# A change to a kernel

A Trainium2 kernel in raw Bass. Each change is traced through the code before it is run; then its result is given, and at the end why.

## The inputs

From the reference program:

~~~python
D_MODEL = 2048
BATCH = 1
SEQ = 256
DEPTH = 1
DEC_BATCH = 8
DEC_SEQ = 8
PAST_LEN = 256
PAGE_SIZE = 128
N_HEADS = 16
HEAD_DIM = D_MODEL // N_HEADS
KV_HEADS = 4
Q_PER_KV = N_HEADS // KV_HEADS
IDX_HEADS = 16
IDX_DIM = 64
TOPK_MAX = 256
Q_BLOCK = 64
N_BUCKETS = 32
MAX_DISTANCE = 128
HG_EXPAND = 128
HG_HEADS = D_MODEL // HG_EXPAND
HG_DK = HG_EXPAND
HG_DV = D_MODEL // HG_HEADS
HG_CHUNK = 32
MEM_LEN = 256
X_HEADS = 4
X_HEAD_DIM = D_MODEL // X_HEADS
D_FF = 11 * D_MODEL // 4
CONV_W = 3
EPS = 1e-6
A_WIDTH = N_HEADS * HEAD_DIM
KV_WIDTH = KV_HEADS * HEAD_DIM
B_WIDTH = HG_HEADS * HG_DV
HG_KWIDTH = HG_HEADS * HG_DK
MERGE_WIDTH = A_WIDTH
MIX_SIZES = (A_WIDTH, KV_WIDTH, KV_WIDTH, IDX_HEADS * IDX_DIM, IDX_HEADS, IDX_DIM,
             HG_KWIDTH, HG_KWIDTH, B_WIDTH, B_WIDTH, MERGE_WIDTH, MERGE_WIDTH)
MIX_WIDTH = sum(MIX_SIZES)
kernel_name = 'hybrid_dsa_hgrn2_memxattn_convffn_step'
~~~

The reference program's inputs, by name, type and shape:

~~~text
x_prompt: float32 [1, 256, 2048]
x_sample: float32 [8, 8, 2048]
mem_prompt: float32 [1, 256, 2048]
cache_k: float32 [1, 20, 128, 4, 128]
cache_v: float32 [1, 20, 128, 4, 128]
cache_idx_k: float32 [1, 20, 128, 64]
cache_mem_k: float32 [1, 8, 256, 4, 512]
cache_mem_v: float32 [1, 8, 256, 4, 512]
state_hgrn: float32 [1, 8, 16, 128, 128]
state_conv: float32 [1, 8, 2, 5632]
page_table: int32 [8, 2]
rel_bias: float32 [32, 16]
hg_lb: float32 [2, 2048]
g_pre_mix: float32 [1, 2048]
w_in: float32 [1, 2048, 16464]
hg_norm: float32 [1, 2048]
w_out: float32 [1, 2048, 2048]
g_post_mix: float32 [1, 2048]
g_pre_x: float32 [1, 2048]
g_mem: float32 [1, 2048]
w_xq: float32 [1, 2048, 2048]
w_xk: float32 [1, 2048, 2048]
w_xv: float32 [1, 2048, 2048]
w_xo: float32 [1, 2048, 2048]
g_post_x: float32 [1, 2048]
g_pre_ffn: float32 [1, 2048]
w_up: float32 [1, 2048, 11264]
conv_w: float32 [1, 3, 5632]
conv_b: float32 [1, 5632]
w_down: float32 [1, 5632, 2048]
g_post_ffn: float32 [1, 2048]
~~~

## The kernel

This version passes the check below. Parts that the changes do not touch are left out, as marked.

~~~python
import math
from contextlib import ExitStack
import numpy as np
import concourse.bass as bass
from concourse import mybir
FP32 = mybir.dt.float32
FP32R = mybir.dt.float32r
I32 = mybir.dt.int32
ALU = mybir.AluOpType
ACT = mybir.ActivationFunctionType
AX = mybir.AxisListType
P = 128
D = 2048
KD = D // P
SEQ = 256
DB, DT = 8, 8
NS = DB * DT
T = SEQ + NS
MEM = 256
# ... lines 20 to 23 left out
KVH, QPK, H = 4, 4, 16
IDX = 64
# ... lines 26 to 36 left out
ARENA = 53184 - R * KD * P - KD * T
# ... lines 38 to 49 left out
def parameter_rows(A):
    vec = [(0, 16 * i, A[n]) for i, n in enumerate(("g_pre_mix", "hg_norm", "g_post_mix", "g_pre_x", "g_mem",
# ... lines 52 to 57 left out
for _name, _cols in (("ident", 128), ("ones", 128), ("level", 6 * 32), ("blocks", 128), ("room", 960), ("causal", 512),
# ... lines 59 to 63 left out
def shape_constants():
# ... lines 65 to 69 left out
    put("ident", np.eye(P))
# ... lines 71 to 75 left out
    for i, l in enumerate(FINE):
# ... lines 77 to 118 left out
def hybrid_layer(nc, A, O, const_dram):
    ctx = ExitStack()
    with ctx:
        def sem(name):
            return ctx.enter_context(nc.semaphore(name))
# ... lines 124 to 129 left out
        arena = ctx.enter_context(nc.sbuf_tensor("arena", [P, ARENA], FP32))
# ... lines 131 to 136 left out
        top = [0]
        def take(*shape):
            n = int(np.prod(shape))
            a = arena[:, top[0]:top[0] + n]
# ... lines 141 to 154 left out
        def bank(i, n=1):
            return psum[:, 512 * i:512 * (i + n)]
        consts = take(NCONST)
        def const(name, rows=P):
            o, n = CONST[name]
            return consts[0:rows, o:o + n]
        ident, ones = const("ident"), const("ones")
# ... lines 162 to 176 left out
        dist_sb = arena[:, SQ_AT + 64:SQ_AT + 64 + NDIST]
        rel_sb = arena[:, SQ_AT + 64 + NDIST:SQ_AT + 64 + NDIST + H]
# ... lines 179 to 182 left out
        MIX = top[0]
        x_raw = arena[:, MIX + 1024:MIX + 1024 + KD * T].rearrange("p (k t) -> p k t", t=T)
        kT = take(KVH, T)
        vN = take(3, 512)
        sel_p = take(2, SEQ)
        sel_s = take(T)
        key_out = take(3, 512)
        ik_out = take(3, IDX)
# ... lines 191 to 196 stand in the diff
        w_ik_lo = alias("w_index_low", arena_at + 4 * C0, KD, 80)
        w_ik_hi = alias("w_index_high", arena_at + 4 * top[0], KD, 80)
        top[0] += KD * 80
        ik_dup = arena[:, C0:C0 + DB * NPG * 2 * IDX].rearrange("p (n o d) -> p n o d", n=DB * NPG, o=2)
        score = take(2, SEQ)
        relu_s = take(2, L_S)
        assert top[0] <= SPLIT_AT
        top[0] = C0 + 2 * KD * 80
# ... lines 205 to 207 left out
        ik_page = key_out.rearrange("p a b -> p (a b)")[:, 0:DB * NPG * IDX].rearrange("p (n d) -> p n d", n=DB * NPG)
        top[0] = X_AT
        ikd = take(T)
# ... lines 211 to 222 left out
        top[0] = C0
# ... lines 224 to 226 left out
        M_HI = SPLIT_AT + KD * (T - MEM)
        m_hi = alias("m_high", arena_at + 4 * M_HI, KD, MEM)
        top[0] = X_AT
# ... lines 230 to 237 left out
        top[0] = CONST["causal"][0]
        ktp = take(KVH, PAST)
# ... lines 240 to 242 left out
        top[0] = BASE
# ... lines 244 to 247 left out
        top[0] = MIX
# ... lines 249 to 274 left out
        top[0] = CONST["causal"][0]
# ... lines 276 to 280 left out
        top[0] = BASE
        qx = take(KD, T)
        top[0] = MIX + KD * T
# ... lines 284 to 287 left out
        top[0] = CONST["level"][0]
        kxT = take(3, XH, MEM)
        px = take(2, MEM)
        smx2 = take(10, 4)
        assert top[0] <= NCONST
        top[0] = MIX
# ... lines 294 to 297 left out
        kx_slot.append(arena[:, SPLIT_AT + KD * T:SPLIT_AT + KD * T + 2 * D].rearrange("p (m d) -> p m d", m=2))
        top[0] = SPLIT_AT
        pxm = take(2, 4, 2 * P)
        pp = take(2, XH, MEM)
        ppT = take(2, 2 * SEQ)
        assert top[0] <= SPLIT_AT + KD * T
        top[0] = BASE
        yT = take(FT, T)
        top[0] = BASE + 3 * D
        conv_rows = take(FF)
        assert top[0] <= BASE + FT * T
        top[0] = CONST["level"][0]
# ... lines 310 to 314 left out
        top[0] = BASE + FT * T
# ... lines 316 to 329 left out
        top[0] = BASE
        x_sample = take(D)[0:NS]
        y_part = take(4, 512)[0:NS]
        x_prompt = arena[:, X_AT:X_AT + 2 * D].rearrange("p (m d) -> p m d", m=2)
# ... lines 334 to 338 left out
        S = {n: sem(n) for n in """
            xT_saved xT_back rows_loaded0 rows_loaded1 rows_loaded2 rows_loaded3 ident_loaded xh_saved const_loaded
            par_loaded pages_loaded extra_loaded ikpage_loaded rel_loaded slab_used bank_free act_step dve_step
            small_in small_out sumsq_done setup_mm setup_evac x_T x_evac rows_act h_ready m_T m_evac x_read ik_evac
            idx_zero iw_evac idx_mm idx_free page_T page_evac dup_ready iqs_ready sidx_mm sidx_relu sidx_sum selected
            out_T out_evac out_sent memo_sent bias_stored bias_loaded bm_ready s_mm s_read s_max s_exp s_prob p_T
# ... lines 345 to 353 left out
        N = type("Semaphores", (), S)
# ... lines 355 to 362 left out
        V_ITEM = [(1, 64), (2, 64), (3, 48), (4, 32), (1, 80), (2, 80), (3, 64), (1, 96)]
# ... lines 364 to 370 left out
        B_IQ, B_K, B_V, B_QQ, B_MEM = 0, 8, 12, 16, 32
# ... lines 372 to 382 left out
        FREE = -2
        Y_CUT, Y_PARTS = 6, (1, 2, 4, 5)
        OUT_BANKS = (3, 4, 5, 6, 7, 0)
        OUT_UNITS = [(q, m) for q in range(3) for m in range(3)] + [(3, 2), (3, 0), (3, 1)]
        OUT_DVE = [u for u, (q, m) in enumerate(OUT_UNITS) if m < 2]
        OUT_ACT = [u for u, (q, m) in enumerate(OUT_UNITS) if m == 2]
        ATT_S = float(P) ** -0.5
        X_S = float(512) ** -0.5
# ... lines 391 to 402 stand in the diff
        mem_v = A["cache_mem_v"][0].rearrange("b (m p) h d -> b p m (h d)", p=P)
        hg_in = A["state_hgrn"][0].rearrange("b h c v -> h c b v")
        hg_out_s = O["new_hgrn_sample"][0].rearrange("b h c v -> h c b v")
        hg_out_p = O["new_hgrn_prompt"][0, 0]
        iq_cols = iq_s.rearrange("p b (j t) -> p b j t", t=DT)
        row_of_token = ident.rearrange("p (i h t) -> p h i t", h=4, t=DT)[:, 0:2]
        ROWS_AT, TURN_AT = [H + 2 * b + 1 for b in range(DB)], [H + 2 * b + 2 for b in range(DB)]
        def two_back(it, per, g):
# ... lines 411 to 413 left out
        def _(sp):
            for m, (_, rows) in enumerate(TOK):
                sp.dma_start(x_rows[0:rows, m, :], x_rows_of[m]).then_inc(rows_loaded[m], 16)
            for g, r0, src in parameter_rows(A)[8:]:
                sp.dma_start(par_rows[r0:r0 + src.shape[0], g, :], src).then_inc(N.par_loaded, 16)
            def slab(s, j, src):
                sp.wait_ge(N.slab_used, s - (R - 1))
                sp.dma_start(ring[:, j], src).then_inc(slab_ready[j], 16)
# ... lines 422 to 434 left out
            stretch(B_QQ, 16, w_in, O_Q)
# ... lines 436 to 442 left out
            with sp.Fori(0, NHG // 2) as it:
                for e in range(2):
                    for g, col in enumerate((O_HF, O_HQ, O_HI, O_HG, O_GA, O_GB)):
# ... lines 446 to 457 left out
            def kx_load(i, src):
                slot, _ = kx_item(i)
                sp.dma_start(kx_slot[slot], src).then_inc(kx_loaded[slot], 16)
# ... lines 461 to 473 left out
            for b in (0, 2, 1, 3, 4, 5, 6, 7):
# ... lines 475 to 480 left out
                slot, _ = V_ITEM[b]
# ... lines 482 to 500 left out
            for q in range(4):
                c = slice(q * 512, (q + 1) * 512)
                sp.wait_ge(N.xo_edve, 2 * q + 2)
                sp.dma_start(O["y_prompt"][0].rearrange("(m p) d -> p m d", p=P)[:, :, c], x_prompt[:, :, c])\
# ... lines 505 to 507 left out
        def _(pe):
            mm, tr = nc.tensor.matmul, nc.tensor.transpose
# ... lines 510 to 529 left out
            def by_chunks(s0, tiles, lo, hi_ready, lo_ready, b0=0):
# ... lines 531 to 547 left out
                if b0 == 0:
                    pe.wait_ge(N.bank_free, s0 + FREE)
# ... lines 550 to 569 left out
            def project_split(s0, tiles, lo, split, count):
# ... lines 571 to 576 left out
                with pe.Fori(1, tiles // R) as it:
                    for j in range(R):
                        pe.wait_ge(N.bank_free, it * R + s0 + j + FREE - 1)
                        three_products(j, it * R + s0 - B_SPLIT + j + 1, lo, split, count).then_inc(N.slab_used, 1)
            def rows_T(m):
                rows = TOK[m][1]
                pe.wait_ge(rows_loaded[m], 16)
                for q in range(4):
# ... lines 585 to 587 left out
                    for c in range(4):
                        f = 4 * q + c
                        last = tr(bank(2 + i % 6)[:, c * rows:(c + 1) * rows], x_rows[0:rows, m, f * P:(f + 1) * P],
                                  ident[0:rows, 0:rows])
# ... lines 592 to 597 left out
            for g, rows in enumerate(PAR_ROWS):
                last = tr(bank(0)[:, g * P:g * P + rows], par_rows[0:rows, g, :], ident[0:rows, 0:rows])
            last.then_inc(N.setup_mm, 1)
            def roots():
                pe.wait_ge(N.x_evac, 12)
                pe.wait_ge(N.small_in, 3)
                for m, (t0, rows) in enumerate(TOK):
                    last = mm(bank(7)[:, t0:t0 + rows], ones[0:rows], diag[0:rows, m, 0:rows], start=True, stop=True)
# ... lines 606 to 615 left out
            def tile(n):
                if n < R:
                    pe.wait_ge(N.x_evac, 11 + n)
                else:
                    pe.wait_ge(N.bank_free, n - 1 + FREE)
# ... lines 621 to 623 left out
            def memory_T(groups):
                pe.wait_ge(N.rows_act, KD + 2)
                for g in groups:
                    if g >= 4:
                        pe.wait_ge(N.m_evac, g - 3)
                    for c in range(2):
                        for m in range(2):
                            at, f = (2 * c + m) * P, 2 * g + c
                            last = tr(bank(3 + g % 4)[:, at:at + P], m_rows[:, m, f * P:(f + 1) * P], ident)
# ... lines 633 to 641 left out
            def index_weights():
                pe.wait_ge(N.ik_evac, 3)
                pe.wait_ge(N.setup_evac, 2)
                for m in range(2):
                    tr(bank(7)[:, m * H:(m + 1) * H], iwT[0:H, m * P:(m + 1) * P], ident[0:H, 0:H])
                mm(bank(7)[:, 64:64 + NS], const("heads_of", H), iwT[0:H, SEQ:T], start=True, stop=True)\
                    .then_inc(N.setup_mm, 1)
            def index_scores(n):
# ... lines 650 to 654 left out
                for hp in range(2):
                    rows = slice(64 * hp, 64 * hp + 64)
                    last = mm(bank(2 + 2 * (n % 2) + hp)[:, 0:kk], iqT[rows, j, qt * P:(qt + 1) * P], ikd[rows, 0:kk],
                              start=True, stop=True)
                last.then_inc(N.idx_mm, 1)
            def values_T(j):
                pe.wait_ge(N.bank_free, B_V + j + 1 + FREE)
# ... lines 662 to 665 left out
                for m, (t0, rows) in enumerate(TOK):
                    last = tr(bank(7)[0:rows, m * P:(m + 1) * P], vT[:, j, t0:t0 + rows], ident)
                last.then_inc(N.v_T, 1)
            def index_pages():
                pe.wait_ge(N.idx_free, 16)
                pe.wait_ge(N.dup_ready, 1)
                for i in range(4):
                    for q in range(4):
                        last = tr(bank(2 + i)[:, q * P:(q + 1) * P], ik_dup[:, 4 * i + q].rearrange("p a d -> p (a d)"),
                                  ident)
                    last.then_inc(N.page_T, 1)
            def sample_scores(b):
                pe.wait_ge(N.page_evac, 5)
                pe.wait_ge(N.iqs_ready, 2)
                if b >= 2:
                    pe.wait_ge(N.sidx_relu, b - 1)
                else:
                    pe.wait_ge(N.v_evac, KVH)
                mm(bank(6 + b % 2)[:, 0:L_S], iq_s[:, b], ik_all[:, b], start=True, stop=True).then_inc(N.sidx_mm, 1)
            def sample_sum(b):
# ... lines 686 to 699 stand in the diff
                    pe.wait_ge(N.rel_loaded, 16)
                    pe.wait_ge(N.const_loaded, 16)
                    mm(bank(7)[0:H, 0:NDIST], rel_sb[0:NB, :], const("dist", NB), start=True, stop=True)\
                        .then_inc(N.setup_mm, 1)
            memory_T(range(4))
            index_keys()
            memory_T(range(4, 8))
            for n in range(B_K, B_MEM):
# ... lines 708 to 710 left out
                if B_V + 1 <= n <= B_V + KVH:
                    values_T(n - B_V - 1)
# ... lines 713 to 715 left out
                if n == B_QQ + 1:
                    index_pages()
                if n == B_QQ + 2:
                    sample_scores(0)
                    sample_scores(1)
                if B_QQ + 3 <= n <= B_QQ + 8:
                    sample_sum(n - B_QQ - 3)
                    sample_scores(n - B_QQ - 1)
# ... lines 724 to 731 stand in the diff
                lo = w_lo[:, j].rearrange("p k n -> p (k n)").rearrange("p (k n) -> p k n", n=512)
                if j == 0:
                    pe.wait_ge(N.bank_free, B_MEM + n + FREE)
                if n < R:
                    pe.wait_ge(N.side_low, n + 2)
                pe.wait_ge(N.slab_hi, B_MEM - B_SPLIT + n + 1)
                for k in range(R):
                    for m in (m_hi, m_lo):
# ... lines 740 to 748 left out
            def scores(u):
                if u >= 2:
                    pe.wait_ge(N.s_read, u - 1)
                b, kv = bank(2 + u % 2), kT[:, u // QPK]
                mm(b[:, 0:P], zq[:, u, 0:P], kv[:, 0:P], start=True, stop=True)
                mm(b[:, P:3 * P], zq[:, u, P:SEQ], kv[:, 0:SEQ], start=True, stop=True).then_inc(N.s_mm, 1)
            def prob_T(u):
# ... lines 756 to 758 left out
                for i in range(3):
                    last = tr(bank(4 + u % 2)[:, i * P:(i + 1) * P], prob[:, u % 2, i * P:(i + 1) * P], ident)
                last.then_inc(N.p_T, 1)
            def weigh(u):
# ... lines 763 to 765 left out
                o, c = bank(6 + u % 2), slice(u // QPK * P, (u // QPK + 1) * P)
                mm(o[:, 0:SEQ], vN[:, 0, c], probT[:, u % 2, 0:SEQ], start=True, stop=False)
                mm(o[:, P:SEQ], vN[:, 1, c], probT[:, u % 2, SEQ:384], start=False, stop=True).then_inc(N.pv_mm, 1)
            def page_T(b):
# ... lines 770 to 773 left out
                for i in range(2):
                    for hh in range(2):
                        for pg in range(NPG):
                            h = 2 * i + hh
                            last = tr(bank(2 + i)[:, (2 * hh + pg) * P:(2 * hh + pg + 1) * P],
                                      k_page[:, b % 2, pg, h * P:(h + 1) * P], ident)
                    last.then_inc(N.kt_T, 1)
            def sample_attention(b):
# ... lines 782 to 788 left out
                for h in range(KVH):
                    q4 = q_b[:, b % 2, 4 * h:4 * h + 4, :].rearrange("p g t -> p (g t)")
                    mm(s[32 * h:32 * h + 32, 0:PAST], q4, ktp[:, h, :], start=False, stop=False, skip_group_check=True)
                    last = mm(s[32 * h:32 * h + 32, PAST:T], q4, kT[:, h, SEQ:T], start=False, stop=True,
                              skip_group_check=True)
                last.then_inc(N.s_mm, 1)
            def sample_T(b):
                pe.wait_ge(N.s_prob, H + b + 1)
                pe.wait_ge(N.p_evac, H + b)
                for i in range(2):
                    tr(bank(5)[:, i * P:(i + 1) * P], prob[:, b % 2, i * P:(i + 1) * P], ident)
                tr(bank(5)[0:NS, 2 * P:3 * P], prob[:, b % 2, PAST:T], ident).then_inc(N.p_T, 1)
            def sample_weigh(b):
# ... lines 802 to 805 left out
                for pg in range(NPG):
                    for h in range(KVH):
                        mm(bank(6)[32 * h:32 * h + 32, 0:P], probT[:, b % 2, pg * P + 32 * h:pg * P + 32 * h + 32],
                           v_page[:, b % 2, pg, h * P:(h + 1) * P], start=pg == 0, stop=False, skip_group_check=True)
                for h in range(KVH):
                    last = mm(bank(6)[32 * h:32 * h + 32, 0:P], probT[0:NS, b % 2, 2 * P + 32 * h:2 * P + 32 * h + 32],
                              vN[0:NS, 2, h * P:(h + 1) * P], start=False, stop=True, skip_group_check=True)
                last.then_inc(N.pv_mm, 1)
            def sample_turn(b):
                pe.wait_ge(N.o_rows, b + 1)
                pe.wait_ge(N.o_evac, H + b)
                tr(bank(7)[:, 0:P], o_rows, ident).then_inc(N.pv_mm, 1)
# ... lines 818 to 849 left out
            def head(it, e, last_head=False):
                k1 = it * 2 + e + 1
                def tile(g):
                    n = 6 * e + g
                    pe.wait_ge(N.bank_free, it * 12 + B_HG + n + FREE - 1)
# ... lines 855 to 871 left out
                def fine_levels(out, count, groups):
                    for i in range(count):
                        kk, qq = (lev[:, FINE[i]], levq[:, FINE[i]]) if FINE[i] < LV else (f_k, hq)
                        for x in groups:
                            g, c = 32 * (x % 4), slice(32 * x, 32 * x + 32)
# ... lines 877 to 883 left out
                pe.wait_ge(N.bank_free, it * 12 + B_HG + 6 * e + 3 + FREE)
                for m, (t0, rows) in enumerate(TOK):
                    last = tr(bank(7)[0:rows, m * P:(m + 1) * P], vf[:, t0:t0 + rows], ident)
# ... lines 887 to 889 left out
                for b in range(2):
                    for g, l, at, w in ((0, 6, 224, 64), (1, 6, 224, 64), (2, 5, 192, 32), (0, 5, 192, 32)):
                        s0 = b * P + 32 * g
                        t0 = b * P + 64 if l == 6 else s0 + 32
                        mm(bank(2 + b)[32 * g:32 * g + 32, at:at + w], lev[:, l, s0:s0 + 32], levq[:, l, t0:t0 + w],
# ... lines 895 to 898 left out
                pe.wait_ge(N.v_evac, KVH + k1)
                for m, (t0, rows) in enumerate(TOK):
                    last = tr(bank(7)[0:rows, m * P:(m + 1) * P], ke[:, t0:t0 + rows], ident)
                last.then_inc(N.ke_T, 1)
                project_one(5)
                def states():
# ... lines 905 to 908 left out
                    for i in range(2):
                        r = slice(32 * i, 32 * i + 32)
# ... lines 911 to 949 left out
            def first_tiles(s0, i, in_hi, tiles):
# ... lines 951 to 959 left out
                pe.wait_ge(N.bank_free, s0 + FREE)
# ... lines 961 to 989 left out
                for j in range(R):
                    pe.wait_ge(N.bank_free, s0 + FREE + (j + 1 if j < 2 else R + j - 1))
                    three_products(j, R + n0 + j + 1, h_lo, N.h_low, KD * (i + 1)).then_inc(N.slab_used, 1)
                last_pass = tiles // R - 1
                with pe.Fori(2, last_pass) as it:
                    for j in range(R):
                        pe.wait_ge(N.bank_free, it * R + s0 + j + FREE - 1)
                        three_products(j, it * R + n0 + j + 1, h_lo, N.h_low, KD * (i + 1)).then_inc(N.slab_used, 1)
                for j in range(R):
                    closes = i == 1 and j == R - 1
                    pe.wait_ge(N.bank_free, last_pass * R + s0 + j + FREE - 1)
# ... lines 1001 to 1005 left out
            pe.wait_ge(N.bank_free, B_XQ + KD + FREE)
            def chunk_T(c):
# ... lines 1008 to 1014 left out
                for x in range(XH):
                    for mt in range(2):
                        at = (x % 2) * MEM + mt * P
                        last = tr(bank(chunk_bank(c) + x // 2)[:, at:at + P],
                                  kx_slot[slot][:, mt, x * 512 + dt * P:x * 512 + (dt + 1) * P], ident)
                last.then_inc(N.kx_T, 1)
            def chunk_scores(c):
# ... lines 1022 to 1024 left out
                if b < DB:
                    g, e = b // 4, b % 4
                    for x in range(XH):
                        last = mm(bank(g)[32 * x:32 * x + 32, 0:MEM], qm[:, g, 4 * x + dt, 32 * e:32 * e + 32],
                                  kxT[:, c % 3, x], start=e == 0 and dt == 0, stop=e == 3 and dt == XD - 1,
                                  skip_group_check=True)
                else:
                    for qt in range(2):
                        for x in range(XH):
                            last = mm(bank(4 + 2 * qt + x // 2)[:, (x % 2) * MEM:(x % 2 + 1) * MEM],
# ... lines 1035 to 1045 left out
            for c in range(XD * DB - 2, K_CHUNKS):
# ... lines 1047 to 1049 left out
                if c == XD * DB + 1:
                    pe.wait_ge(N.sx_prob, 2)
                    for g in range(2):
                        for mt in range(2):
                            last = tr(bank(0)[:, (2 * g + mt) * P:(2 * g + mt + 1) * P], px[:, g, mt * P:(mt + 1) * P], ident)
# ... lines 1055 to 1065 left out
            def prompt_T(x):
                if x >= 2:
                    pe.wait_ge(N.px_evac, x - 1)
                for mt in range(2):
                    for qt in range(2):
                        last = tr(bank(2 + x % 2)[:, mt * 256 + qt * P:mt * 256 + (qt + 1) * P],
                                  pp[:, qt, x, mt * P:(mt + 1) * P], ident)
# ... lines 1073 to 1083 left out
            def values_T(g):
                pe.wait_ge(N.ox_evac, g + 1)
                for dt in range(XD):
                    last = tr(bank(2 + g)[:, dt * P:(dt + 1) * P], oS[:, g, dt * P:(dt + 1) * P], ident)
# ... lines 1088 to 1113 left out
            for f in range(FT):
                last = tr(bank(4 + f // 32)[:, (f % 32) * 16:(f % 32) * 16 + 16], conv_rows[0:16, f * P:(f + 1) * P],
                          ident[0:16, 0:16])
            last.then_inc(N.conv_T, 1)
            first_tiles(B_UP, 1, IN_UP, 2 * FT)
            with pe.Fori(0, KD // 2) as it:
                for e in range(2):
                    pe.wait_ge(N.bank_free, it * 2 + B_DOWN + e + FREE - 1)
# ... lines 1122 to 1134 left out
            def rows_out(u):
                q, m = OUT_UNITS[u]
                t0, rows = TOK[m]
                pe.wait_ge(N.n_t, 4 * q + 4)
                if u == 5:
                    pe.wait_ge(N.bank_free, B_DOWN + KD - 1 + FREE)
# ... lines 1141 to 1144 left out
                for c in range(4):
                    last = tr(bank(OUT_BANKS[u % 6])[0:rows, c * P:(c + 1) * P], hT[:, 4 * q + c, t0:t0 + rows], ident)
# ... lines 1147 to 1151 left out
            for b in (1, 2):
                for m, r0, r1 in ((0, 0, P), (1, 0, P), (2, 0, NS), (2, NS, P)):
                    t0 = TOK[m][0]
                    last = mm(bank(b)[r0:r1, m:m + 1], sqacc[:, t0:t0 + r1 - r0], ones[:, 0:1], start=True, stop=True)
# ... lines 1156 to 1159 left out
        def _(dve):
# ... lines 1161 to 1190 left out
            for g, rows in enumerate(PAR_ROWS):
# ... lines 1192 to 1199 left out
            for m in range(3):
                last = V.tensor_scalar(diag[:, m], ident, small[:, 24 + m:25 + m], None, ALU.mult)
# ... lines 1202 to 1214 left out
            for q in range(4):
                c = slice(4 * q, 4 * q + 4)
# ... lines 1217 to 1237 left out
            for i, src in enumerate((par[:, 1, 76:120], par[:, 2, 0:44], par[:, 2, 44:88], par[:, 1, 32:76])):
                st.did(V.tensor_copy(conv_par[:, :, i], src))
# ... lines 1240 to 1251 left out
            def memory_evac(g):
                dve.wait_ge(N.m_T, g + 1)
                for c in range(2):
                    f = 2 * g + c
                    last = V.tensor_scalar(mT[:, f], bank(3 + g % 4)[:, c * MEM:(c + 1) * MEM], G_MEM[:, f:f + 1], None, ALU.mult)
# ... lines 1257 to 1264 left out
            dve.wait_ge(N.bank_free, B_K + FREE)
            for par_, off in ((0, 0), (1, 64)):
                rows = slice(off, off + 64)
# ... lines 1268 to 1276 left out
            def index_head(n):
# ... lines 1278 to 1280 left out
                for hp in range(2):
                    dst = score[:, qt, 0:kk] if j == 0 and hp == 0 else score_t[:, (2 * n + hp) % 4, 0:kk]
                    ins = V.tensor_scalar(dst, bank(2 + 2 * (n % 2) + hp)[:, 0:kk], 0.0,
# ... lines 1284 to 1292 left out
            def top(w, rounds, rows):
                for _ in range(rounds):
# ... lines 1295 to 1325 left out
                dve.wait_ge(N.selected, 3)
            for n in range(8):
                index_head(2 * n)
                index_head(2 * n + 1)
                low(B_K + 3 + n)
            prompt_begin(0)
            low(19)
            prompt_end(0)
            low(20)
# ... lines 1335 to 1340 stand in the diff
            low(28)
            sample_end()
            for n in range(29, B_MEM):
                low(n)
            for q in range(4):
                c = slice(4 * q, 4 * q + 4)
                dve.wait_ge(N.side_high, q + 2)
                V.tensor_tensor(m_lo[:, c], mT[:, c], m_hi[:, c].bitcast(FP32), ALU.subtract).then_inc(N.side_low, 1)
                if q < 2:
                    low(B_MEM + q)
# ... lines 1351 to 1357 stand in the diff
                    V.tensor_copy(mem_out[:, 1, c], bank(1)[:, c]).then_inc(N.bank_free, 1)
            def logits(u):
                dve.wait_ge(N.s_mm, u + 1)
                dve.wait_ge(N.bm_ready, 2 * u + 2)
                if u >= 2:
                    dve.wait_ge(N.p_T, u - 1)
                V.scalar_tensor_tensor(prob[:, u % 2], bank(2 + u % 2)[:, 0:384], ATT_S, bm[:, u % 2], ALU.mult, ALU.add)\
                    .then_inc(N.s_read, 1)
                dve.wait_ge(N.s_read, u + 1)
# ... lines 1367 to 1409 left out
            def input_low(src, lo, n0, chunks=range(4)):
                for q in chunks:
                    c = slice(4 * q, 4 * q + 4)
                    dve.wait_ge(N.in_hi, n0 + q + 1)
                    V.tensor_tensor(lo[:, c], src[:, c], x_hi[:, c].bitcast(FP32), ALU.subtract).then_inc(N.in_lo, 1)
            def out_low(q):
                c = slice(4 * q, 4 * q + 4)
# ... lines 1417 to 1428 left out
            def head(it, e, last_head=False):
                k1 = it * 2 + e + 1
                s0 = it * 12 + B_HG + 6 * e + FREE
# ... lines 1432 to 1464 left out
                def pairs(rows, nb, nl, src, out):
                    am = a_m[0:rows, 0:nb * nl * 32].rearrange("p (b l t) -> p b l t", b=nb, l=nl)
                    lv = level[0:rows, 0:nl * 32].rearrange("p (o l t) -> p o l t", o=1, l=nl).broadcast_to([rows, nb, nl, 32])
                    st.then(V.tensor_tensor(am, src.rearrange("p b (l t) -> p b l t", l=nl), lv, ALU.mult))
# ... lines 1469 to 1545 left out
            def squares_split(s0, i):
                st.then(V.memset(sqacc, 0.0))
                for f in range(KD - 1):
                    if f < 2:
                        slab_low(s0 + f + 2, f + 2)
                    dve.wait_ge(N.bank_free, s0 + FREE + f + 1)
# ... lines 1552 to 1555 left out
            def slab_low_part(n, j, half):
                c = slice(8 * half, 8 * half + 8)
# ... lines 1558 to 1569 left out
            def between(i, nv, g_pre, in_hi, s0):
                inverse_root(nv, 3 * i + 2)
                dve.wait_ge(N.bank_free, s0 + FREE)
# ... lines 1573 to 1607 left out
            def sample_max(g):
                dve.wait_ge(N.sx_mm, 16 * (g + 1))
                st.then(V.tensor_reduce(smx2[:, 8, g:g + 1], bank(g)[:, 0:MEM], AX.X, ALU.max, negate=True))
# ... lines 1611 to 1639 left out
            for qt in range(2):
                dve.wait_ge(N.px_exp, 4 * qt + 4)
                st.then(V.reciprocal(smx2[:, qt, :], smx2[:, 4 + qt, :]))
                V.tensor_tensor(pp[:, qt], pp[:, qt], smx2[:, qt, :].rearrange("p (x o) -> p x o", o=1)
                                .broadcast_to([P, XH, MEM]), ALU.mult).then_inc(N.px_prob, 1)
# ... lines 1645 to 1660 left out
            def conv_gate(it, e, more, ba=0, bz=1, first=()):
# ... lines 1662 to 1673 left out
                dve.wait_ge(N.bank_free, it * 4 + B_UP + 2 * e + 1 + FREE)
# ... lines 1675 to 1696 left out
                dve.wait_ge(N.bank_free, s1 + 1 + FREE)
# ... lines 1698 to 1722 left out
            y_low(0, slice(0, DOWN_K))
# ... lines 1724 to 1731 left out
            y_low(1, slice(0, Y_CUT))
            y_low(1, slice(Y_CUT, DOWN_K))
            y_low(2, slice(0, DOWN_K))
            down_low(0, 0, 2)
            y_low(3, slice(0, DOWN_K))
            def down_tile(it, e, last, first=False):
# ... lines 1738 to 1745 left out
                dve.wait_ge(N.bank_free, it * 2 + B_DOWN + FREE + e + 1)
# ... lines 1747 to 1775 left out
        def _(act):
# ... lines 1777 to 1781 left out
            for g, r0, src in parameter_rows(A)[:8]:
                act.dma_start(par_rows[r0:r0 + src.shape[0], g, :], src).then_inc(N.par_loaded, 16)
            act.preload_act_table_set("natural_log_exp_and_others")
            act.wait_ge(N.small_in, 1)
            for m, (_, rows) in enumerate(TOK):
# ... lines 1787 to 1803 left out
            def input_chunk(q):
                c = slice(4 * q, 4 * q + 4)
# ... lines 1806 to 1813 left out
            def evacuate(n, dst):
                act.wait_ge(N.slab_used, n + 1)
                F(dst, bank(n % 2)[:, 0:T], ACT.Copy).then_inc(N.bank_free, 1)
            def tile(n, dst):
                act.wait_ge(N.slab_used, n + 1)
                slab_high((n + 2) % R, 16 * ((n + 2) // R + 1))
                evacuate(n, dst)
# ... lines 1821 to 1845 left out
            keys = bank(2)[0:IDX]
            F(iwT[0:H], bank(2)[64:64 + H, 0:T], ACT.Copy, scale=(IDX ** -0.5) * (H ** -0.5)).then_inc(N.ik_evac, 1)
            F(ikd[0:64], keys[:, 0:T], ACT.Copy).then_inc(N.ik_evac, 1)
            F(ikd[64:P], keys[:, 0:T], ACT.Copy).then_inc(N.ik_evac, 1)
            act.dma_start(xh_dram, x_hi.bitcast(FP32)).then_inc(N.xh_saved, 16)
            for n in range(B_K, B_MEM):
                if n == B_QQ + 8:
                    act.wait_ge(N.idx_mm, 16)
                    act.wait_ge(N.iqs_ready, 2)
                if B_QQ <= n < B_QQ + KVH:
                    act.wait_ge(N.v_T, n - B_QQ + 1)
                if n == B_MEM - 2:
                    evacuate(n, zq[:, n - B_QQ])
                    break
                tile(n, kT[:, n - B_K] if n < B_V else vT[:, n - B_V] if n < B_QQ else zq[:, n - B_QQ])
                if B_V + 1 <= n <= B_V + KVH:
                    j = n - B_V - 1
                    act.wait_ge(N.v_T, j + 1)
                    F(vN[:, 0:2, j * P:(j + 1) * P], bank(7)[:, 0:2 * P].rearrange("p (m c) -> p m c", m=2), ACT.Copy)
                    F(vN[0:NS, 2, j * P:(j + 1) * P], bank(7)[0:NS, 2 * P:3 * P], ACT.Copy).then_inc(N.v_evac, 1)
                if n == B_QQ + 1:
                    for i in range(4):
                        act.wait_ge(N.page_T, i + 1)
                        F(ik_all[:, 2 * i:2 * i + 2, 0:PAST], bank(2 + i).rearrange("p (b s) -> p b s", b=2), ACT.Copy)\
                            .then_inc(N.page_evac, 1)
                    act.wait_ge(N.ik_evac, 3)
                    F(ik_all[:, :, PAST:L_S], ikd[:, SEQ:T].rearrange("p (b t) -> p b t", t=DT), ACT.Copy)\
                        .then_inc(N.page_evac, 1)
                if B_QQ + 2 <= n <= B_QQ + 8:
                    for b in ((0, 1) if n == B_QQ + 2 else (n - B_QQ - 1,)):
                        act.wait_ge(N.sidx_mm, b + 1)
# ... lines 1877 to 1889 stand in the diff
                F(m_hi[:, 4 * q:4 * q + 4], mT[:, 4 * q:4 * q + 4], ACT.Copy).then_inc(N.side_high, 1)
                if q == 0:
                    slab_high(B_MEM % R, 16 * (B_MEM // R + 1))
                if q == 1:
                    evacuate(B_MEM - 1, zq[:, H - 1])
                    slab_high((B_MEM + 1) % R, 16 * ((B_MEM + 1) // R + 1))
            def high(n):
                slab_high(n % R, 16 * ((B_MEM + n) // R + 1))
            def memory_evac(n):
                act.wait_ge(N.slab_used, B_MEM + n + 1)
# ... lines 1900 to 1906 stand in the diff
                        F(mem_out[:, 0, c], bank(0)[:, c], ACT.Copy).then_inc(N.bank_free, 1)
            def send(n):
                if n % R == R - 1:
                    G = n // R
                    act.wait_ge(N.bank_free, B_MEM + n + 1 + FREE)
                    act.dma_start((new_mk if G < 4 else new_mv)[:, :, (G % 4) * 512:(G % 4 + 1) * 512], mem_out)\
                        .then_inc(N.memo_sent, 16)
            def exps(u):
# ... lines 1915 to 2025 left out
            def input_high(src, heads=0, chunks=range(4)):
                for q in chunks:
                    if heads:
                        act.wait_ge(N.head_done, heads * (q + 1))
                    F(x_hi[:, 4 * q:4 * q + 4], src[:, 4 * q:4 * q + 4], ACT.Copy).then_inc(N.in_hi, 1)
            act.wait_ge(N.o_evac, H + DB)
            act.wait_ge(N.memo_sent, 128)
            def forget(it, e, b=None):
# ... lines 2034 to 2036 left out
                act.wait_ge(N.bank_free, s0 + FREE + 1)
                st.then(F(f_e, f_e, ACT.Ln, bias=ones[:, 0:1]))
                F(f_k, f_e, ACT.Exp, scale=-1.0).then_inc(N.f_gate, 1)
            def head(it, e, last_head=False):
# ... lines 2041 to 2065 left out
                act.wait_ge(N.v_T, KVH + k1)
# ... lines 2067 to 2077 left out
                act.wait_ge(N.bank_free, s0 + FREE + 6)
# ... lines 2079 to 2144 left out
            act.wait_ge(N.bank_free, B_XQ + KD + FREE)
# ... lines 2146 to 2149 left out
            def sample_exp(g):
                act.wait_ge(N.sx_max, g + 1)
                F(px[:, g], bank(g)[:, 0:MEM], ACT.Exp, bias=smx2[:, 8, 2 + g:3 + g], scale=X_S,
# ... lines 2153 to 2160 left out
            for qt in range(2):
                act.wait_ge(N.px_max, qt + 1)
                for x in range(XH):
                    F(pp[:, qt, x], bank(4 + 2 * qt + x // 2)[:, (x % 2) * MEM:(x % 2 + 1) * MEM], ACT.Exp,
# ... lines 2165 to 2233 left out
            y_high(0, slice(0, DOWN_K))
# ... lines 2235 to 2242 left out
            y_high(1, slice(0, Y_CUT))
            y_high(1, slice(Y_CUT, DOWN_K))
            act.wait_ge(N.slab_used, B_DOWN)
            act.wait_ge(N.y_done, FT)
            y_high(2, slice(0, DOWN_K))
            down_high(0, 0, 2)
            y_high(3, slice(0, DOWN_K))
# ... lines 2250 to 2279 left out
            for i, u in enumerate(OUT_ACT):
# ... lines 2281 to 2283 left out
            act.dma_start(O["y_sample"].rearrange("b t d -> (b t) d"), x_sample).then_inc(N.final_sent, 16)
        @block.gpsimd
        def _(pool):
# ... lines 2287 to 2295 left out
            pool.wait_ge(N.idx_zero, 2)
            for i in range(DB * NPG):
                pg = pool.value_load(pages[0:1, i:i + 1], min_val=0, max_val=POOL - 1)
                pool.dma_start(ik_page[:, i, :], A["cache_idx_k"][0][ds(pg, 1)].rearrange("o s d -> (o s) d"))\
                    .then_inc(N.ikpage_loaded, 16)
            pool.wait_ge(N.setup_evac, 2)
            pool.dma_start(bias_dram, dist_sb[0:H, :].rearrange("h (o n) -> h o n", o=1).broadcast_to([H, COPIES, NDIST])).then_inc(N.bias_stored, 16)
            pool.wait_ge(N.ikpage_loaded, 16 * DB * NPG)
# ... lines 2304 to 2314 stand in the diff
                return bass.AP(tensor=bias_dram.tensor, offset=offset, ap=ap)
            at = DIST0 - (SEQ - 1) + P - 1
            for p in range(0, P, COPIES):
                rows = slice(p, p + COPIES)
                pool.dma_start(toep_rows[rows], table(at - p, [[NDIST - 1, COPIES], [COPIES * NDIST, H - 1], [1, SEQ]]))\
                    .then_inc(N.bias_loaded, 16)
                pool.dma_start(toep[H - 1][rows], table((H - 1) * COPIES * NDIST + at - p, [[NDIST - 1, COPIES], [1, SEQ]]))\
                    .then_inc(N.bias_loaded, 16)
            for h in range(H):
                rows = slice(h * DT, (h + 1) * DT)
# ... lines 2325 to 2359 left out
            def head(it, e, last_head=False):
# ... lines 2361 to 2364 left out
                pool.wait_ge(N.v_evac, KVH + k1)
# ... lines 2366 to 2422 left out
            conv_prompt = O["new_conv_prompt"][0, 0].rearrange("c (f i d) -> i c f d", i=4, d=32)
            conv_sample = O["new_conv_sample"][0].rearrange("b j (f i d) -> i (b j) f d", i=4, d=32)
            for half in range(2):
                f = slice(half * (FT // 2), (half + 1) * (FT // 2))
                pool.wait_ge(N.conv_T, half + 2)
                for i in range(4):
                    pool.dma_start(conv_prompt[i][:, f], conv_turned[half][32 * i:32 * i + 2]).then_inc(N.out_sent, 16)
                    pool.dma_start(conv_sample[i][:, f], conv_turned[half][32 * i + 2:32 * i + 18]).then_inc(N.out_sent, 16)
            pool.wait_ge(N.x_fetched, 32)
            for i in range(4):
# ... lines 2433 to 2439 stand in the diff
    "y_prompt": (1, SEQ, D), "y_sample": (DB, DT, D),
    "new_k_prompt": (1, 1, SEQ, KVH, P), "new_v_prompt": (1, 1, SEQ, KVH, P), "new_idx_k_prompt": (1, 1, SEQ, IDX),
    "new_k_sample": (1, DB, DT, KVH, P), "new_v_sample": (1, DB, DT, KVH, P), "new_idx_k_sample": (1, DB, DT, IDX),
    "new_mem_k_prompt": (1, 1, MEM, XH, 512), "new_mem_v_prompt": (1, 1, MEM, XH, 512),
    "new_hgrn_prompt": (1, 1, NHG, P, P), "new_hgrn_sample": (1, DB, NHG, P, P),
    "new_conv_prompt": (1, 1, 2, FF), "new_conv_sample": (1, DB, 2, FF),
}
def kernel(**inputs):
# ... lines 2448 to 2455 left out
    O = {n: nc.dram_tensor("out_" + n, s, FP32, kind="ExternalOutput").ap() for n, s in OUT_SHAPES.items()}
    hybrid_layer(nc, A, O, A["shape_constants"])
    r = run_bass_kernel_spmd(nc, [arrays], core_ids=[0])
    return tuple(r.results[0]["out_" + n] for n in OUT_SHAPES)
~~~

## The check

Each version is built for the chip and then run in the instruction-level simulator with its race detector on. The run must end, and the outputs must be finite and agree with the reference within bounds. A version can fail by a data race, a semaphore race, a deadlock, NaN or inf, wrong values, a read of memory that it has not written, or a refusal by the build. The simulator fills memory that was never written with NaN and refuses most reads of bytes that still belong to an earlier tile. The race detector takes semaphore waits and drains, with what follows from them, as order. Queue order serves between TensorE's matmuls and transposes, except in the row-tile case below; on another engine it does not order a compute instruction's write after an earlier compute instruction's read, whatever the distance. It also counts as data races, when nothing orders them, two engines on one PSUM bank and 32-partition quadrant, reads included; two matmuls from different row tiles of one tiling mode into one bank and quadrant; and two Pool instructions in which different Q7 cores both read or both write the same 16 partitions, the cores being counted from each operand's start partition. A wait on an engine's compute instruction covers its earlier compute instructions. Most reads of SBUF or PSUM bytes last written under another tensor's name are refused, padding included.

## Change 1, to the kernel above

~~~diff
--- before.py
+++ after.py
@@ -191,6 +191,9 @@
         m_lo = alias("m_low", arena_at + 4 * top[0], KD, MEM)
         mT = take(KD, MEM)
         mem_out = key_out[:, 0:2]
+        key_rows = key_out.rearrange("p a b -> p (a b)")[:, 0:KVH * SEQ].rearrange("p (b h d) -> p b h d", h=KVH, d=32)
+        key_rows_s = key_out.rearrange("p a b -> p (a b)")[:, KVH * SEQ:KVH * T].rearrange("p (b h d) -> p b h d", h=KVH, d=32)
+        ik_rows = arena[0:IDX, top[0] - KD * MEM - 3 * IDX - 256:top[0] - KD * MEM - 3 * IDX - 256 + T].rearrange("p (b d) -> p b d", d=32)
         C0 = top[0]
         top[0] = C0
         w_ik = take(KD, 80)
@@ -391,12 +394,12 @@
         TOK = [(0, P), (P, P), (SEQ, NS)]
         x_rows_of = [A["x_prompt"][0, 0:P], A["x_prompt"][0, P:SEQ], A["x_sample"].rearrange("b t d -> (b t) d")]
         mem_rows_of = A["mem_prompt"][0].rearrange("(m p) d -> p m d", p=P)
-        new_k = O["new_k_prompt"][0, 0].rearrange("(m p) h d -> p m (h d)", p=P)
+        new_k = O["new_k_prompt"][0, 0].rearrange("(t b) h (i d) -> i t (b h) d", t=32, d=32)
         new_v = O["new_v_prompt"][0, 0].rearrange("(m p) h d -> p m (h d)", p=P)
-        new_ik = O["new_idx_k_prompt"][0, 0].rearrange("(m p) d -> p m d", p=P)
-        new_ks = O["new_k_sample"][0].rearrange("b t h d -> (b t) (h d)")
+        new_ik = O["new_idx_k_prompt"][0, 0].rearrange("(t b) (i d) -> i t b d", t=32, d=32)
+        new_ks = O["new_k_sample"][0].rearrange("b t h d -> (b t) h d").rearrange("(t b) h (i d) -> i t (b h) d", t=32, d=32)
         new_vs = O["new_v_sample"][0].rearrange("b t h d -> (b t) (h d)")
-        new_iks = O["new_idx_k_sample"][0].rearrange("b t d -> (b t) d")
+        new_iks = O["new_idx_k_sample"][0].rearrange("b t d -> (b t) d").rearrange("(t b) (i d) -> i t b d", t=32, d=32)
         new_mk = O["new_mem_k_prompt"][0, 0].rearrange("(m p) h d -> p m (h d)", p=P)
         new_mv = O["new_mem_v_prompt"][0, 0].rearrange("(m p) h d -> p m (h d)", p=P)
         mem_k = A["cache_mem_k"][0].rearrange("b (m p) h d -> b p m (h d)", p=P)
@@ -686,14 +689,6 @@
                 pe.wait_ge(N.sidx_relu, b + 1)
                 mm(bank(2)[0:NS, 0:L_S], w_sel[:, b], relu_s[:, b % 2], start=b == 0, stop=b == DB - 1)\
                     .then_inc(N.sidx_sum, 1)
-            def keys_out():
-                for m, (t0, rows) in enumerate(TOK):
-                    for h in range(KVH):
-                        last = tr(bank(3 + m)[0:rows, h * P:(h + 1) * P], kT[:, h, t0:t0 + rows], ident)
-                    last.then_inc(N.out_T, 1)
-                for m, (t0, rows) in enumerate(TOK):
-                    last = tr(bank(6)[0:rows, m * IDX:(m + 1) * IDX], ikd[0:IDX, t0:t0 + rows], ident[0:IDX, 0:IDX])
-                last.then_inc(N.out_T, 1)
             for n in range(2, B_K):
                 tile(n)
                 if n == 6:
@@ -724,8 +719,6 @@
                 if n == B_QQ + 9:
                     sample_sum(DB - 2)
                     sample_sum(DB - 1)
-                if n == B_QQ + 10:
-                    keys_out()
             def memory_slab(n):
                 j = n % R
                 hi = w_hi[:, j % 2].rearrange("p k n -> p (k n)").rearrange("p (k n) -> p k n", n=512)
@@ -1335,6 +1328,13 @@
             prompt_begin(1)
             low(21)
             prompt_end(1)
+            dve.wait_ge(N.bank_free, B_V + FREE)
+            dve.wait_ge(N.ik_evac, 3)
+            dve.wait_ge(N.dup_ready, 1)
+            for src, rows in ((kT[:, :, 0:SEQ], key_rows), (kT[:, :, SEQ:T], key_rows_s)):
+                V.transpose(rows, src.rearrange("p h (t b) -> p b h t", t=32)).then_inc(N.out_evac, 1)
+            for c, b in ((slice(0, SEQ), slice(0, 8)), (slice(SEQ, T), slice(8, 10))):
+                V.transpose(ik_rows[:, b], ikd[0:IDX, c].rearrange("p (t b) -> p b t", t=32)).then_inc(N.out_evac, 1)
             for n in range(22, 28):
                 low(n)
             sample_begin()
@@ -1351,7 +1351,7 @@
             def memory_out(n):
                 G = n // R
                 dve.wait_ge(N.slab_used, B_MEM + n + 1)
-                dve.wait_ge(N.out_sent, 96)
+                dve.wait_ge(N.out_sent, 16 * 14)
                 if G:
                     dve.wait_ge(N.memo_sent, 16 * G)
                 for c in (slice(0, MEM), slice(MEM, 2 * MEM)):
@@ -1877,13 +1877,6 @@
                         if b >= 2:
                             act.wait_ge(N.sidx_sum, b - 1)
                         F(relu_s[:, b % 2], bank(6 + b % 2)[:, 0:L_S], ACT.Relu).then_inc(N.sidx_relu, 1)
-                if n == B_QQ + 10:
-                    for m, (_, rows) in enumerate(TOK):
-                        act.wait_ge(N.out_T, m + 1)
-                        F(key_out[0:rows, m], bank(3 + m)[0:rows], ACT.Copy).then_inc(N.out_evac, 1)
-                    act.wait_ge(N.out_T, 4)
-                    F(ik_out[:, 0:2], bank(6)[:, 0:2 * IDX].rearrange("p (m c) -> p m c", m=2), ACT.Copy).then_inc(N.out_evac, 1)
-                    F(ik_out[0:NS, 2], bank(6)[0:NS, 2 * IDX:3 * IDX], ACT.Copy).then_inc(N.out_evac, 1)
             act.wait_ge(N.x_read, 2)
             act.wait_ge(N.xh_saved, 16)
             for q in range(4):
@@ -1900,7 +1893,7 @@
                 if n % R == R - 1:
                     G = n // R
                     if G == 0:
-                        act.wait_ge(N.out_sent, 96)
+                        act.wait_ge(N.out_sent, 16 * 14)
                     else:
                         act.wait_ge(N.memo_sent, 16 * G)
                     for c in (slice(0, MEM), slice(MEM, 2 * MEM)):
@@ -2304,11 +2297,18 @@
             pool.wait_ge(N.x_read, 1)
             G.tensor_copy(ik_dup, ik_page.rearrange("p n (o d) -> p n o d", o=1).broadcast_to([P, DB * NPG, 2, IDX]))\
                 .then_inc(N.dup_ready, 1)
-            pool.wait_ge(N.out_evac, 5)
+            pool.wait_ge(N.out_evac, 4)
             pool.wait_ge(N.v_evac, KVH)
-            for dst, src in ((new_k, key_out[:, 0:2]), (new_ks, key_out[0:NS, 2]), (new_v, vN[:, 0:2]),
-                             (new_vs, vN[0:NS, 2]), (new_ik, ik_out[:, 0:2]), (new_iks, ik_out[0:NS, 2])):
+            for dst, src in ((new_v, vN[:, 0:2]), (new_vs, vN[0:NS, 2])):
                 pool.dma_start(dst, src).then_inc(N.out_sent, 16)
+            for i in range(4):
+                rows = slice(32 * i, 32 * i + 32)
+                pool.dma_start(new_k[i], key_rows[rows].rearrange("p b h d -> p (b h) d")).then_inc(N.out_sent, 16)
+                pool.dma_start(new_ks[i], key_rows_s[rows].rearrange("p b h d -> p (b h) d")).then_inc(N.out_sent, 16)
+            for i in range(2):
+                rows = slice(32 * i, 32 * i + 32)
+                pool.dma_start(new_ik[i], ik_rows[rows, 0:8]).then_inc(N.out_sent, 16)
+                pool.dma_start(new_iks[i], ik_rows[rows, 8:10]).then_inc(N.out_sent, 16)
             pool.wait_ge(N.selected, 3)
             pool.wait_ge(N.bias_stored, 16)
             def table(offset, ap):
@@ -2433,7 +2433,7 @@
                 pool.wait_ge(N.xo_eact, i + 1)
                 y = x_sample[:, i * 512:(i + 1) * 512]
                 G.tensor_tensor(y, y, y_part[:, i], ALU.add).then_inc(N.xo_pool, 1)
-            pool.wait_ge(N.out_sent, 96 + 16 * 16)
+            pool.wait_ge(N.out_sent, 16 * 14 + 16 * 16)
             pool.wait_ge(N.state_sent, 32 * NHG)
             pool.wait_ge(N.memo_sent, 128)
 OUT_SHAPES = {
~~~

### Trace

**Step 1, the hunks.**
- Layout: adds `key_rows` and `key_rows_s` over `key_out`, and `ik_rows` by arithmetic on `top[0]`.
- DRAM views: `new_k`, `new_ks`, `new_ik`, `new_iks` become 32-block views with leading index `i`.
- PE: removes `keys_out` (banks 3 to 6, semaphore `out_T`) and its call at `B_QQ + 10`.
- DVE: after `prompt_end(1)`, adds three waits and four `V.transpose`, each incrementing `out_evac`.
- DVE `memory_out` and ACT's copy into `mem_out`: the `out_sent` wait goes from 96 to 224.
- ACT: removes the evacuations into `key_out` and `ik_out`.
- Pool: `out_evac` 5 becomes 4; six DMAs become 2 + 4·2 + 2·2.
- Pool's final wait becomes 224 + 256.

**Step 2, where the new views lie.** `key_out` has 1536 floats. `key_rows` takes 0:1024, which is b=8, h=4, d=32. `key_rows_s` takes 1024:1280, which is b=2. For `ik_rows`, `top[0]` stands after `mT = take(KD, MEM)`. `m_lo` is an alias at the place where `mT` starts and takes nothing. Subtracting `KD * MEM` gives the end of `ik_out`, `3 * IDX` gives its start, and 256 gives `key_out` offset 1280. So `ik_rows` covers `key_out` 1280:1536 plus 64 floats of `ik_out`, 320 in all, or b=10 with d=32. It touches neither `key_rows_s` nor `mT`. All three belong to `arena`, so no tensor name changes.

**Step 3, is the index arithmetic right?** The Trainium skill says a VectorE transpose turns each 32×32 block independently. The source `kT[:, :, 0:SEQ]` as `p b h t` with t=32 has steps 1, 320 and 8. Block (b, h) on partition group i gives `key_rows[32i+t, b, h, d] = kT[32i+d, h, 8t+b]`. The DRAM view `(t b) h (i d)` puts token 8t+b and feature 32i+d there. First: t=0, b=0 is token 0. Middle: t=16, b=3 is token 131. Last: t=31, b=7 is token 255. For the sample rows b=2, the token is 2t+b, last 63, and both sides agree. The merge `(b h)` in DRAM has b step 512 = 4·128, so it is legal.

**Step 4, the index keys.** The source `ikd[0:IDX, 0:256]` becomes [64, 8, 32] and goes to `ik_rows[:, 0:8]`. Columns 256:320 become [64, 2, 32] and go to 8:10. `new_ik[i]` is [32, 8, 32] for i=0,1, with feature 32i+d. `new_iks[i]` is [32, 2, 32]. The shapes match and all 64 features are covered.

**Step 5, operand legality.** Source and destination are fp32 SBUF, starting at partition 0, with 128 or 64 partitions and at most three free dims. Each innermost run is 32. Partitions come from dim 0 alone. The Trainium skill asks that both dims be multiples of 32 and names no dtype restriction. The existing `conv_turned` DMAs, with `(f i d)`, i=4, d=32, suggest the same block form, but their producer is left out. Builder acceptance of the four-dim pattern is therefore a residual risk.

**Step 6, are `kT` and `ikd` complete when read?** In `tile(n)` the PE waits `n - 1 + FREE` for tile n-2, so tile k evacuated means `bank_free` = k+1+FREE. `dve.wait_ge(N.bank_free, B_V + FREE)` is 10, meaning tile 11, the last K tile, is out. ACT's three `ik_evac` increments are `iwT`, `ikd[0:64]` and `ikd[64:P]`, so the wait for 3 covers the whole source.

**Step 7, does the DVE write overtake a reader of `key_out`?** `ik_page` occupies `key_out` 0:1024. Its reader is Pool's copy into `ik_dup`, which increments `dup_ready`, and DVE waits for 1. `x_raw` spans MIX+1024 to MIX+6144 and covers all three views. Queue order does not protect other engines' old reads, so a chain of waits is needed here. `kT[:, 3]` ends at MIX+1280, inside `x_raw`, and ACT wrote it before `bank_free` 10. Tiles up to 11 also needed the finished high and low inputs. The wait for 10 thus follows the input split. The exact lines for `xT_saved` and `x_read` are left out.

**Step 8, who overwrites `ikd` or `kT` after the new reads?** Before, PE read them near tile 26; now DVE reads them between `low(21)` and `low(22)`. PE needs the low parts from 22 on, and a wait on a later DVE instruction covers these transposes. So whatever was ordered behind PE's old position is also behind DVE's read. Pool's `toep` loads come after `pool.wait_ge(N.out_evac, 4)`. No printed overwriter escapes.

**Step 9, the semaphore counts.** The `out_evac` increments are 2 + 2 = 4, and Pool waits for 4. The DMAs are 2 for values, 8 for keys and 4 for index keys, so 14, giving 224. `mem_out` is `key_out` 0:1024; both its writers, ACT at G == 0 and DVE's `memory_out`, wait for `16 * 14`, so no partial count passes them. The final wait is 224 + 256, and the conv loop issues 2·4·2 = 16 DMAs. No printed line still waits for 96, for `out_evac` 5 or for `out_T`. Left-out lines cannot be checked.

**Step 10, can the new waits deadlock?** DVE has already produced low parts up to 21, so PE can run through tile 11 and ACT can evacuate it. `dup_ready` depends on Pool's earlier waits for index pages and `x_read`. PE itself needs it in `index_pages` after tile 17. Pool's `out_evac` wait sits after its `dup_ready` increment, so there is no cycle. Pool needs `v_evac` 4, which comes from ACT after tile 16, also without `out_evac`.

**Step 11, what the removed block guarded.** `keys_out` wrote banks 3 to 6 and ACT read them; both are gone together. Earlier bank readers remain guarded: `sample_scores` waits `page_evac` 5, and `sample_sum` waits `sidx_relu` b+1, 8 on the last. Matmuls on banks 0 and 1 continue. Later uses of banks 3 to 6 gain no competitor, since the new transposes touch no PSUM.

**Step 12, the DMA side.** Each `new_k[i]` has 32·32 = 1024 runs of 128 bytes, about 64 per engine. That is slow but far from a known limit. Destinations name each element once, and the sources are three-dim with a contiguous last dim.

**Step 13, weighing.** No fault follows from the printed lines. The riskiest access is the DVE write of `key_rows` over `ik_page`, closed by `dve.wait_ge(N.dup_ready, 1)`. The reuse of `mem_out` is closed by the two waits for `16 * 14`. What remains is builder acceptance of the strided transpose and unseen waits on the touched semaphores. The forecast is that the version will pass.

Verdict before the run: it passes the check (chance of passing: 84 in 100).

### Result

The version passed the check. It also gave the right result on a Trainium2 chip.

## Why change 1 passed

A near version failed with a semaphore race:

~~~text
SemaphoreRace: Pool (I-19944) waits for semaphore $145 out_sent >= 352, which can be met by Pool (I-19916) (incremented it to 240), Pool (I-19917) (incremented it to 256), Pool (I-19918) (incremented it to 272), Pool (I-19919) (incremented it to 288), Pool (I-19920) (incremented it to 304), Pool (I-19921) (incremented it to 320), Pool (I-19922) (incremented it to 336), Pool (I-19923) (incremented it to 352) and also by Pool (I-19925) (incremented it to 368), Pool (I-19926) (incremented it to 384), Pool (I-19927) (incremented it to 400), Pool (I-19928) (incremented it to 416), Pool (I-19929) (incremented it to 432), Pool (I-19930) (incremented it to 448), Pool (I-19931) (incremented it to 464 [cut]
~~~

From that version to this one:

~~~diff
--- before.py
+++ after.py
@@ -2434,5 +2434,5 @@
                 y = x_sample[:, i * 512:(i + 1) * 512]
                 G.tensor_tensor(y, y, y_part[:, i], ALU.add).then_inc(N.xo_pool, 1)
-            pool.wait_ge(N.out_sent, 96 + 16 * 16)
+            pool.wait_ge(N.out_sent, 16 * 14 + 16 * 16)
             pool.wait_ge(N.state_sent, 32 * NHG)
             pool.wait_ge(N.memo_sent, 128)
~~~

The easiest place to break was the count on `out_sent`. The change replaces six output DMAs by 2 + 4·2 + 2·2 = 14, so they add 14·16 = 224 instead of 96. The conv loop then adds 2·4·2 = 16 more, or 256, and the total is 480. The last line, `pool.wait_ge(N.out_sent, 16 * 14 + 16 * 16)`, asks for exactly 480, so every increment is needed.

The near version kept `96 + 16 * 16` = 352, which is 224 + 128: eight conv DMAs' worth out of sixteen. Its message lists I-19916 to I-19923, which bring the count from 224 to 352 (the first to 240), and also I-19925 onward at 368 and up. These are likely the loop's two halves. The rule comes from the message: a wait must not be one that can also be met by an increment it did not count, when that increment is ordered neither after the wait nor after the increments that the wait counted. The DMA skill page agrees, since only the full count says that all data has landed.

The reuse of `mem_out` over `key_rows` is kept by the two `wait_ge(N.out_sent, 16 * 14)`. The conv stores wait for `conv_T` and come later, so 224 there means the fourteen stores. The write of `key_rows` over `ik_page` is closed by `dve.wait_ge(N.dup_ready, 1)`. Versions without those waits: not run.

The trace in hindsight. The forecast was right. Step 9 decided it: it recounts 14 DMAs, 224, and a final wait of 224 + 256, which is the line the near version lacked. Step 13 ranks the `dup_ready` wait as riskiest, though the near run failed on the final count, which step 9 had already closed. The result settles the doubt of step 5: the build accepts the strided fp32 `V.transpose`, and the values are right. Steps 7 and 9 left the unseen `x_read` and `out_sent` lines open, and step 8 argued reuse only from printed overwriters; the pass shows no fault there. Step 5's link to `conv_turned` was a guess.

To carry over. When a change alters how many DMAs increment a shared semaphore, recount every wait on it, the kernel's last one included, and check that every increment a threshold does not count is ordered after the wait or after the increments it counts.
